# A change to a kernel

A Trainium2 kernel in Tile. Each change is traced through the code before it is run; then its result is given, and at the end why.

## The inputs

From the reference program:

~~~python
D_MODEL = 1024
BATCH = 1
SEQ = 512
DEPTH = 2
CHUNK = 64
N_MIXERS = 2
N_MAMBA = (DEPTH + 1) // 2
N_RWKV = DEPTH // 2
N_VRES = max(N_RWKV - 1, 0)
D_FF = 2816
FFN_HALF = 0.5
NORM_EPS = 1e-6
N_NORMS = 6
M_EXPAND = 2
M_D_INNER = M_EXPAND * D_MODEL
M_HEADDIM = 64
M_HEADS = M_D_INNER // M_HEADDIM
M_GROUPS = 8
M_HPG = M_HEADS // M_GROUPS
M_D_STATE = 128
M_D_CONV = 4
M_CONV_DIM = M_D_INNER + 2 * M_GROUPS * M_D_STATE
M_D_IN_PROJ = M_D_INNER + M_CONV_DIM + M_HEADS
M_DT_MIN = 0.001
M_DT_MAX = 0.1
M_NORM_EPS = 1e-5
R_HEAD = 64
R_HEADS = D_MODEL // R_HEAD
R_DECAY_LORA = 64
R_AAA_LORA = 64
R_MV_LORA = 32
R_GATE_LORA = 128
R_N_SHIFT = 6
R_LNX_EPS = 64e-5
R_L2_EPS = 1e-12
kernel_name = "hybrid_mamba2_rwkv7_macaron_sandwich"
_first_inputs = setup_inputs
_narrow_inputs = setup_inputs
~~~

The reference program's inputs, by name, type and shape:

~~~text
x: float32 [1, 512, 1024]
norms: float32 [2, 6, 1024]
ffn_w_in: float32 [2, 2, 1024, 5632]
ffn_w_out: float32 [2, 2, 2816, 1024]
m_in_proj: float32 [1, 1024, 6176]
m_conv_w: float32 [1, 4, 4096]
m_conv_b: float32 [1, 4096]
m_dt_bias: float32 [1, 32]
m_A_log: float32 [1, 32]
m_D: float32 [1, 32]
m_norm_w: float32 [1, 2048]
m_out_proj: float32 [1, 2048, 1024]
r_mix: float32 [1, 6, 1024]
r_w_rkv: float32 [1, 3, 1024, 1024]
r_w_o: float32 [1, 1024, 1024]
r_w0: float32 [1, 1024]
r_w1: float32 [1, 1024, 64]
r_w2: float32 [1, 64, 1024]
r_a0: float32 [1, 1024]
r_a1: float32 [1, 1024, 64]
r_a2: float32 [1, 64, 1024]
r_v0: float32 [0, 1024]
r_v1: float32 [0, 1024, 32]
r_v2: float32 [0, 32, 1024]
r_g1: float32 [1, 1024, 128]
r_g2: float32 [1, 128, 1024]
r_k_k: float32 [1, 1024]
r_k_a: float32 [1, 1024]
r_r_k: float32 [1, 16, 64]
r_lnx_w: float32 [1, 1024]
r_lnx_b: float32 [1, 1024]
~~~

## The kernel

This version passes the check below. Parts that the changes do not touch are left out, as marked.

~~~python
from contextlib import ExitStack
from itertools import chain
import numpy as np
import concourse.bass as bass
import concourse.bacc as bacc
import concourse.tile as tile
from concourse import mybir
from concourse.bass_utils import run_bass_kernel_spmd
F32 = mybir.dt.float32
F32R = mybir.dt.float32r
I32 = mybir.dt.int32
AF = mybir.ActivationFunctionType
# ... lines 13 to 16 left out
P = 128
T = 512
HT = 256
HALF = (slice(0, 256), slice(256, 512))
SLAB = 1024
D = 1024
KD = D // P
DFF = 2816
KF = DFF // P
EPS = 1e-6
MG = 8
MH = 32
MEPS = 1e-5
# ... lines 30 to 33 left out
V_NW = V_D + 16
V_DT = V_NW + 16
V_AL = V_DT + 1
V_MIX = V_AL + 32
# ... lines 38 to 44 left out
V_END = V_LB + 8
C_ID, C_ONE, C_TRI = 0, 128, 256
C_END = 384
R_SCAN, R_AB, R_G, R_BO, R_CM, R_SEL = 0, 512, 640, 1024, 1152, 1280
R_END = 1536
# ... lines 50 to 55 stand in the diff
        self.loaded, self.parts = [], []
        self.pos = 0
        self.lo_eng = nc.vector
        self.ahead, self.split_ahead = ahead, split_ahead
        self.limit = len(aps)
        self.hold = False
    def _load(self, upto):
        while len(self.loaded) < min(upto + 1, self.limit):
            ap = self.aps[len(self.loaded)]
            n = ap.shape[-1]
            t = self.raw.tile([P, SLAB], F32, tag="raw", name=f"raw{len(self.loaded)}")
            self.nc.sync.dma_start(t[:, :n], ap)
            self.loaded.append((t, n))
    def _split(self, upto):
        while len(self.parts) < min(upto + 1, self.limit):
            i = len(self.parts)
            self._load(i)
            t, n = self.loaded[i]
            hi = self.split.tile([P, SLAB], F32R, tag="whi", name=f"whi{i}")
            lo = self.split.tile([P, SLAB], F32R, tag="wlo", name=f"wlo{i}")
            self.nc.scalar.copy(hi[:, :n], t[:, :n])
            self.lo_eng.tensor_tensor(out=lo[:, :n], in0=t[:, :n], in1=hi[:, :n].bitcast(F32), op=ALU.subtract)
            self.parts.append((hi, lo))
    def pause_after(self, n):
        self.limit = self.pos + n
    def resume(self):
        self.limit = len(self.aps)
        self._load(self.pos + 3)
    def prefetch(self, i=None):
        i = self.pos - 1 if i is None else i
        self._load(i if self.hold else i + self.ahead)
        self._split(i if self.hold else i + self.split_ahead)
    def get(self):
        i = self.pos
        self.pos += 1
        self.prefetch(i)
# ... lines 92 to 97 stand in the diff
        raise NotImplementedError
    def pre_x(self, hf, k):
        t, sl = self.t, HALF[hf]
        if hf == 0:
            if k == 0:
                self.x, self.sqs = [], []
                self.rs = t.slot("rs")
            self.x.append((t.slot("xh", F32R), t.slot("xl", F32R)))
        g = t.vec[:, self.gi * 8 + k: self.gi * 8 + k + 1]
        xh, xl = self.x[k]
        self.nc.scalar.mul(xh[:, sl], t.h[k][:, sl], g)
        t.stt(xl[:, sl], t.h[k][:, sl], g, xh[:, sl].bitcast(F32), ALU.mult, ALU.subtract)
    def ready(self, hf):
        self.sqs.append(self.t.squares(HALF[hf], KD))
# ... lines 112 to 118 stand in the diff
        raise NotImplementedError
class Trunk:
    def __init__(self, ctx, tc, ins, out, plan=("ffn0", "mamba", "ffn1", "ffn2", "rwkv", "ffn3")):
        nc = self.nc = tc.nc
        self.tc, self.ins = tc, ins
        self.const = ctx.enter_context(tc.tile_pool(name="const", bufs=1))
        self.small = ctx.enter_context(tc.tile_pool(name="small", bufs=4))
        self.ps = ctx.enter_context(tc.tile_pool(name="ps", bufs=8, space=PSUM))
        self.dram = ctx.enter_context(tc.tile_pool(name="dram", bufs=1, space=DRAM))
        raw = ctx.enter_context(tc.tile_pool(name="raw", bufs=4))
        split = ctx.enter_context(tc.tile_pool(name="split", bufs=8))
        self.slots = ctx.enter_context(tc.tile_pool(name="slots", bufs=56))
# ... lines 131 to 133 left out
        self.stream = Stream(nc, raw, split, [ap for s in stages for ap in s.slabs()])
        self.h = [self.slot("h") for _ in range(KD)]
        x = ins["x"].rearrange("p (k t) -> p k t", k=KD)
        self.vec = self.const.tile([P, V_END], F32, tag="vec", name="vec")
        self.cst = self.const.tile([P, C_END], F32, tag="cst", name="cst")
        nc.scalar.dma_start(self.vec, ins["vec"])
        for hf in range(2):
            for k in range(KD):
                (nc.scalar if k % 2 else nc.gpsimd).dma_start(self.h[k][:, HALF[hf]], x[:, k, HALF[hf]])
        nc.scalar.dma_start(self.cst, ins["cst"])
        self.ident = self.cst[:, C_ID:C_ID + P]
        self.ones = self.cst[:, C_ONE:C_ONE + P]
        self.tri = self.cst[:, C_TRI:C_TRI + P]
        self.new_rs()
        first = stages[0]
        for hf in range(2):
# ... lines 150 to 158 stand in the diff
        return self.slots.tile([P, T], dtype, tag="s", name=name)
    def bank(self, name):
        return self.ps.tile([P, T], F32, tag="ps", name=name)
    def mm(self, out, lhsT, rhs, start, stop=True):
        self.nc.tensor.matmul(out, lhsT, rhs, start=start, stop=stop, skip_group_check=True)
    def mm3(self, out, w, x, start, stop):
        self.mm(out, w[0], x[0], start, False)
        self.mm(out, w[0], x[1], False, False)
        self.mm(out, w[1], x[0], False, stop)
    def parts(self, t):
        hh, hl = self.slot("hh", F32R), self.slot("hl", F32R)
        self.nc.scalar.copy(hh, t)
        self.nc.vector.tensor_tensor(out=hl, in0=t, in1=hh.bitcast(F32), op=ALU.subtract)
        return hh, hl
    def tt(self, out, a, b, op, eng=None):
        (eng or self.nc.vector).tensor_tensor(out=out, in0=a, in1=b, op=op)
    def stt(self, out, a, s, b, op0, op1):
        self.nc.vector.scalar_tensor_tensor(out=out, in0=a, scalar=s, in1=b, op0=op0, op1=op1)
# ... lines 177 to 191 left out
    def row_sums(self, ssq, nb, acc=None):
        acc = self.rs_bank if acc is None else acc
        for b in range(nb):
            for j, s in enumerate(ssq):
                self.mm(acc[:, b:b + 1], s[:, b * P:(b + 1) * P], self.ones[:, 0:1],
                        start=(b == 0 and j == 0), stop=(j == len(ssq) - 1))
    def row_rstd(self, nb, mean, eps, acc=None):
        acc = self.rs_bank if acc is None else acc
        ms = self.small.tile([P, 32], F32, tag="ms", name="ms")[:, :nb]
        self.nc.vector.tensor_scalar(out=ms, in0=acc[:, :nb], scalar1=mean, scalar2=eps, op0=ALU.mult, op1=ALU.add)
        r = self.small.tile([P, 32], F32, tag="rr", name="rr")[:, :nb]
        self.rsqrt(r, ms)
        return r
    def row_spread(self, r, nb, rb=None):
        rb = self.rs_bank[:, HT:] if rb is None else rb
        for b in range(nb):
            self.mm(rb[:, b * P:(b + 1) * P], r[:, b:b + 1].broadcast_to([P, P]), self.ident, start=(b == 0))
        return rb
    def squares(self, sl, step):
        res = []
        for k in range(KD):
            s2 = self.slot("sq")[:, :HT]
            self.nc.scalar.square(s2, self.h[k][:, sl])
            if k % step:
                self.tt(res[-1], res[-1], s2, ALU.add, self.nc.gpsimd)
# ... lines 217 to 252 stand in the diff
            nc.scalar.square(sq, a)
            if mp in (1, 2):
                self.tt(sqs[hf][0], sqs[hf][0], sq, ALU.add, nc.gpsimd)
            else:
                sqs[hf].append(sq)
            z = self.slot("tg")
            for j in range(2):
                g = self.vec[:, gi * 8 + 2 * mp + j:gi * 8 + 2 * mp + j + 1]
                v = slice(j * HT, (j + 1) * HT)
                nc.vector.tensor_scalar(out=z[:, v], in0=a[:, v], scalar1=g, scalar2=None, op0=ALU.mult)
            tg[hf].append(z)
        def norm(hf):
            self.row_sums([s[:, v] for s in sqs[hf] for v in HALF], 2)
            r = self.row_rstd(2, 1.0 / D / scale ** 2, EPS / scale ** 2)
            yield
            rb = self.row_spread(r, 2)
            for z in tg[hf]:
                v = z.rearrange("p (j t) -> p j t", j=2)
                self.tt(v, v, rb.unsqueeze(1).broadcast_to([P, 2, HT]), ALU.mult)
            yield
            for k in range(KD):
                h = self.h[k][:, HALF[hf]]
                self.tt(h, h, tg[hf][k // 2][:, HALF[k % 2]], ALU.add, nc.gpsimd if k % 2 else nc.vector)
# ... lines 276 to 297 stand in the diff
            step(ha, 2)
# ... lines 299 to 312 stand in the diff
        for k in range(KD):
            for o, w, c in outs:
                self.mm3(o, [a[:, c + k * step: c + k * step + m] for a in w], [a[:, t0:t0 + n] for a in x[k]],
                         first and k == 0, k == KD - 1)
class Output(Stage):
    def __init__(self, t, out):
        self.t, self.nc = t, t.nc
        self.o = out.rearrange("p (k t) -> p k t", k=KD)
    def pre_x(self, hf, k):
        (self.nc.sync if k % 2 else self.nc.scalar).dma_start(self.o[:, k, HALF[hf]], self.t.h[k][:, HALF[hf]])
    def ready(self, hf):
        pass
# ... lines 325 to 331 stand in the diff
        f = {0: 0, 4: 1, 6: 2, 10: 3}[self.gi]
        return [self.t.ins["win"][f, j] for j in range(2 * KF)] + [self.t.ins["wout"][f, j] for j in range(KF)]
    def head(self, hf):
        t = self.t
        if hf == 0:
            self.hw = [t.stream.get() for _ in range(2 * self.HEAD)]
            self.hb, self.hid = [], {}
        banks = [t.bank("head") for _ in range(self.HEAD)]
        self.hb.append(banks)
        for k in range(KD):
            for j in range(self.HEAD):
                for i in range(2):
                    ms = slice(k * P, (k + 1) * P)
                    t.mm3(banks[j][:, HALF[i]], [a[:, ms] for a in self.hw[2 * j + i]],
                          [a[:, HALF[hf]] for a in self.x[k]], k == 0 and i == 0, k == KD - 1)
            yield
    def gate(self, j, sl, n, gu):
# ... lines 349 to 352 left out
        t.tt(g, gu[0], self.rs[:, sl], ALU.mult)
        self.nc.scalar.activation(g, g, AF.Silu)
        t.tt(u, gu[1], self.rs[:, sl], ALU.mult)
        t.tt(self.hid[j][:, sl], g, u, ALU.mult)
    def body(self, nxt):
        t = self.t
        def gates(hf):
# ... lines 360 to 374 stand in the diff
    def slabs(self):
        ins = self.t.ins
        return [ins["mdt"]] + [ins["min"][j] for j in range(48)] + [ins["mout"][j] for j in range(16)]
    def head(self, hf):
        t = self.t
        if hf == 0:
            self.hw = [t.stream.get() for _ in range(3)]
            self.dtb, self.hb = t.bank("dt"), []
        b = t.bank("head")
        self.hb.append(b)
        for k in range(KD):
            x = [a[:, HALF[hf]] for a in self.x[k]]
            t.mm3(self.dtb[:MH, HALF[hf]], [a[:, k * MH:(k + 1) * MH] for a in self.hw[0]], x,
                  k == 0 and hf == 0, k == KD - 1)
            for i in range(2):
                t.mm3(b[:, HALF[i]], [a[:, k * P:(k + 1) * P] for a in self.hw[1 + i]], x,
                      k == 0 and i == 0, k == KD - 1)
            yield
    def softplus(self, out, x, n):
        t, nc = self.t, self.nc
        sm = lambda nm: t.small.tile([P, P], F32, tag="sp_" + nm, name=nm, bufs=1)[:, :n]
        e, s, q, p = sm("e"), sm("s"), sm("q"), sm("p")
        t.stt(e, x, -1.0, x, ALU.mult, ALU.max)
        nc.scalar.activation(e, e, AF.Exp, scale=-1.0)
        nc.vector.tensor_scalar(out=s, in0=e, scalar1=2.0, scalar2=None, op0=ALU.add)
        nc.vector.reciprocal(out=s, in_=s)
        t.tt(s, s, e, ALU.mult)
        t.tt(q, s, s, ALU.mult)
        nc.vector.tensor_scalar(out=p, in0=q, scalar1=1.0 / 17, scalar2=None, op0=ALU.mult)
        for d in (15, 13, 11, 9, 7, 5, 3):
            t.stt(p, p, 1.0 / d, q, ALU.add, ALU.mult)
        t.stt(p, p, 1.0, s, ALU.add, ALU.mult)
        nc.vector.tensor_scalar(out=e, in0=x, scalar1=0.0, scalar2=None, op0=ALU.max)
        t.stt(out, p, 2.0, e, ALU.mult, ALU.add)
    def body(self, nxt):
        t, nc = self.t, self.nc
        vec, rs = t.vec, self.rs
# ... lines 412 to 451 stand in the diff
            nc.scalar.activation(a, raw, AF.Identity, scale=w(3), bias=vec[:, V_CB + ti: V_CB + ti + 1])
            for s in (1, 2, 3):
# ... lines 454 to 506 stand in the diff
                px = t.bank("xT")
                for c in range(2):
                    for q, xf in enumerate((x0, x1)):
                        nc.tensor.transpose(px[:, (2 * c + q) * P:(2 * c + q + 1) * P],
                                            xf[:, (2 * cp + c) * P:(2 * cp + c + 1) * P], t.ident)
                a, b = t.slot("xd"), t.slot("xe")
                v = lambda z: z.rearrange("p (c h d) -> p c h d", c=2, h=4)
                bc = lambda z: z[:, 2 * cp:2 * cp + 2, hs].unsqueeze(3).broadcast_to([P, 2, 4, 64])
                t.tt(v(a), v(px), bc(dt3), ALU.mult)
# ... lines 516 to 530 stand in the diff
            for c in range(3):
                pst = t.bank("dS")
                t.mm(pst[:, :256], bt[:, c * P:(c + 1) * P], xe[c // 2][:, (c % 2) * 256:(c % 2 + 1) * 256], True)
                s = t.slot("S")[:, :256]
                if c == 0:
                    nc.scalar.copy(s, pst[:, :256])
                else:
                    v = lambda z: z.rearrange("p (h d) -> p h d", h=4)
                    t.tt(v(s), v(st[-1]), eend3[:, c, hs].unsqueeze(2).broadcast_to([P, 4, 64]), ALU.mult)
                    t.tt(s, s, pst[:, :256], ALU.add)
                st.append(s)
            yield
            ys, sqs = [], []
            for q, (xf, zf) in enumerate(((x0, z0), (x1, z1))):
                py = t.bank("y")
                for c in range(4):
                    for part in range(2):
                        if part and not c:
                            continue
                        for hh in range(2):
                            hl = 2 * q + hh
# ... lines 552 to 560 stand in the diff
                s2 = t.slot("sq")
# ... lines 562 to 596 stand in the diff
        (w1, a1, g1), (w2a2, g2) = ([ins[n][j] for j in range(c)] for n, c in (("rl1", 3), ("rl2", 2)))
        return k[:6] + [w1] + k[6:] + [a1, w2a2] + r + v + [g1] + [g2] + [ins["rwo"][j] for j in range(8)]
# ... lines 599 to 605 stand in the diff
        self.r = t.row_rstd(2, 1.0 / D, EPS)
    def mix(self, i, sl, xs, ks=range(KD)):
        t, prev = self.t, None
        a, b = max(sl.start, 1), sl.stop
        def split(k, m, x):
            self.nc.scalar.copy(x[0][:, sl], m[:, sl])
            t.tt(x[1][:, sl], m[:, sl], x[0][:, sl].bitcast(F32), ALU.subtract, self.nc.vector if k % 3 == 2 else self.nc.gpsimd)
        for k in ks:
            c, u, m = i * 8 + k, self.u[k], t.slot("xm")
            if len(xs) <= k:
                xs.append((t.slot("xmh", F32R), t.slot("xml", F32R)))
# ... lines 617 to 620 left out
            t.stt(m[:, a:b], u[:, a - 1:b - 1], t.vec[:, V_MIX + c:V_MIX + c + 1], m[:, a:b], ALU.mult, ALU.add)
            if prev:
                split(*prev)
            prev = k, m, xs[k]
            yield
        split(*prev)
    def head(self, hf):
        t = self.t
        sl = HALF[hf]
        if hf == 0:
            self.hw = [t.stream.get() for _ in range(self.HEAD)]
            self.om = t.small.tile([P, 48], F32, tag="om", name="om", bufs=1)
            self.nc.vector.tensor_scalar(out=self.om, in0=t.vec[:, V_MIX:V_MIX + 48], scalar1=-1.0, scalar2=1.0,
                                         op0=ALU.mult, op1=ALU.add)
            self.u = [t.slot("u") for _ in range(KD)]
            self.xk = []
            self.pk = [t.bank("pk") for _ in range(self.HEAD)]
        rb = t.row_spread(self.r, 2, t.bank("rows")[:, :HT])
        mx = self.mix(2, sl, self.xk)
        for k in range(KD):
            t.stt(self.u[k][:, sl], t.h[k][:, sl], t.vec[:, self.gi * 8 + k: self.gi * 8 + k + 1], rb, ALU.mult, ALU.mult)
            next(mx)
            if k:
                self.keys(hf, k - 1)
            yield
        next(mx, None)
        self.keys(hf, KD - 1)
# ... lines 648 to 652 left out
    def body(self, nxt):
        t, nc = self.t, self.nc
        vec = t.vec
# ... lines 656 to 674 left out
        sm = lambda nm, n: t.small.tile([P, n], F32, tag=nm, name=nm, bufs=1)
# ... lines 676 to 681 left out
        t.stream.split_ahead = 3
        t.stream.pause_after(25)
        def col_sums(acc, j, sq, nb, first):
            for b in range(nb):
                c = 2 * (nb * j + b)
                t.mm(acc[:, c:c + 2], sq[:, b * P:(b + 1) * P], sel, first and b == 0)
        def head_rows(out, r, j, nb):
            for b in range(nb):
                for h in range(2):
                    c = 2 * (nb * j + b) + h
                    t.mm(out[h * 64:h * 64 + 64, b * P:(b + 1) * P], r[:, c:c + 1].broadcast_to([P, 64]),
                         t.ident, b == 0)
            return out
        def key_out(i, bank):
            k, sq = t.slot("k"), t.slot("sq")
            nc.scalar.copy(k, bank)
            nc.scalar.activation(sq, bank, AF.Square, scale=ps(i, V_KK))
            nc.sync.dma_start(k_d[i], k)
            return sq
        def project(x):
            o = t.bank("pj")
            t.proj([(o, t.stream.get(), 0)], x, 0, T)
            return o
        def low(out, x, first, last):
            w = t.stream.get()
            for k in range(KD):
                t.mm3(out, [a[:, k * P:(k + 1) * P] for a in w], x[k], first and k == 0, last and k == KD - 1)
# ... lines 709 to 717 stand in the diff
        for i in range(4, 8):
            o = project(self.xk)
            for j in list(sqs):
                col_sums(kacc, j, sqs.pop(j), 4, j == 0)
            step(mx, 5)
# ... lines 723 to 725 left out
        col_sums(kacc, 7, sqs.pop(7), 4, False)
        low(pw, xa, False, True)
        step(mx, 3)
        hid = t.slot("lh")
        nc.scalar.activation(hid[0:64], pw[0:64], AF.Tanh)
        nc.scalar.copy(hid[64:P], pw[64:P])
        wah = t.parts(hid)
        nc.vector.tensor_scalar(out=kss, in0=kacc[:, :64], scalar1=1e-24, scalar2=None, op0=ALU.max)
        kr_n = sm("krn", 64)
        t.rsqrt(kr_n, kss)
        step(mx, 10)
        w2a2 = t.stream.get()
# ... lines 738 to 750 left out
        st, ks = {}, {}
# ... lines 752 to 760 left out
        def decay(i):
            sg, al, e, _ = st[i]
# ... lines 763 to 766 left out
        def operands(i):
            en, al, e, rows = st.pop(i)
            k = ks.pop(i)
            ar = t.stream.split.tile([P, SLAB], F32, tag="whi", name="ars")
# ... lines 771 to 789 left out
        def finish_ops(i, pr):
            ar, bk, e = st[i]
# ... lines 792 to 801 left out
        def keep(i, pm):
            gs = t.slot("gs")
            c4 = lambda z: z.rearrange("p (c t) -> p c t", c=4)
# ... lines 805 to 815 left out
            tm = [t.stream.raw.tile([P, 32, 32], F32, tag="raw", name="tm") for _ in range(2)]
# ... lines 817 to 837 left out
        ident = t.ident
        arb, tz, sb = [], [], []
        def buffers(gq):
            z2 = [t.stream.split.tile([P, SLAB], F32, tag=tag, name="arb") if gq else
                  t.stream.raw.tile([P, SLAB], F32, tag="raw", name="arb") for tag in ("whi", "wlo")]
# ... lines 843 to 851 left out
        def load(cq, gq):
            un = units[cq, gq] = {"ar": [], "bk": []}
            for j in range(2):
                for nm, src in (("ar", ard), ("bk", bkd)):
                    z = t.slot(nm)
                    nc.sync.dma_start(z.rearrange("p (i x) -> p i x", i=2), src[cq, gq, :, 2 * j:2 * j + 2, :])
                    un[nm].append(z)
            for il in range(4):
                for h in range(2):
                    hp = slice(64 * h, 64 * h + 64)
                    nc.sync.dma_start(arb[gq][il][hp].rearrange("p (c h t) -> p c h t", c=2, h=2)[:, :, h, :],
                                      ard[cq, gq, hp, il, :].rearrange("p (c t) -> p c t", c=2))
        def inverses(cq, gq):
            tzz = tz[gq]
            r11 = units[cq, gq]["r11"] = t.slot("r11")
            for c2 in range(2):
                ha = 1 - c2
# ... lines 869 to 874 left out
        def prep(cq, gq):
            un = units[cq, gq]
            ar, bk, bd, tzz = un["ar"], un.pop("bk"), arb[gq], tz[gq]
            un["tz"] = tzz
            gs = []
            g4 = [t.stream.split.tile([P, SLAB], F32, tag="whi" if gq else "wlo", name="G") for _ in range(2)]
# ... lines 881 to 896 left out
            for c2 in range(2):
                hv, ha = slice(c2 * 64, c2 * 64 + 64), slice(64 - c2 * 64, P - c2 * 64)
# ... lines 899 to 931 left out
            bt = []
            for c2 in range(2):
                pb = t.bank("bT")
# ... lines 935 to 941 left out
            pt = t.bank("T12")
# ... lines 943 to 959 left out
        vs, pr = [], None
# ... lines 961 to 963 left out
        for n in range(2 * NP):
# ... lines 965 to 981 left out
            if n < NP:
                pr = o
# ... lines 984 to 997 left out
            if n >= 2 * NP - 2:
                if n == 2 * NP - 2:
                    first = prep(0, 0)
                step(first, 3 if n % 2 else 2)
        for _ in inv:
# ... lines 1003 to 1012 left out
        def advance(cq, gq):
# ... lines 1014 to 1018 left out
            for c2 in range(2):
                n = 2 * cq + c2
                ha, hr = slice(64 - c2 * 64, P - c2 * 64), slice(c2 * 64, c2 * 64 + 64)
# ... lines 1022 to 1031 left out
                xs = t.slot("xs")
# ... lines 1033 to 1057 left out
        xo = []
        g2 = t.stream.get()
        def finish(hf):
            sl = HALF[hf]
            acc = t.bank("vacc")
# ... lines 1063 to 1070 left out
            ms, r = (t.small.tile([P, 32], F32, tag=nm, name=nm) for nm in ("ms", "rr"))
# ... lines 1072 to 1090 left out
        for _ in first:
            pass
        fin = finish(0)
        for j in range(NP - 1):
            if j + 2 < NP:
                load(*us[j + 2])
            if j:
                inverses(*us[j + 1])
            side = prep(*us[j + 1]) if j else second
            for n in advance(*us[j]):
                step(side, n)
                if j >= 4:
                    step(fin)
        t.stream.resume()
        for _ in fin:
            pass
        for i in range(NP):
            xo.append((t.slot("xmh", F32R), t.slot("xml", F32R)))
            split(i, HALF[0])
        def last():
            yield from advance(*us[-1])
            yield from finish(1)
            for k in range(KD):
# ... lines 1114 to 1120 stand in the diff
    a["x"] = f("x")[0].T.reshape(KD, P, T).transpose(1, 0, 2).reshape(P, KD * T)
    a["win"] = f("ffn_w_in").reshape(4, KD, P, 2, KF, P).transpose(0, 4, 3, 2, 1, 5).reshape(4, 2 * KF, P, KD * P)
    a["wout"] = f("ffn_w_out").reshape(4, KF, P, D)
    w = f("m_in_proj")[0]
    a["mdt"] = w[:, 6144:].reshape(KD, P, MH).transpose(1, 0, 2).reshape(P, KD * MH)
    tiles = w[:, :6144].reshape(KD, P, 48, P).transpose(2, 1, 0, 3)
    order = []
# ... lines 1128 to 1134 stand in the diff
    a["vec"] = np.concatenate([
        f("norms").reshape(12, KD, P).transpose(2, 0, 1).reshape(P, 96),
        f("m_conv_w")[0].reshape(4, 32, P).transpose(2, 1, 0).reshape(P, 128),
        col(f("m_conv_b")[0], 32),
        col(np.repeat(f("m_D")[0], 64), 16),
        col(f("m_norm_w")[0], 16),
        dtb,
        np.repeat(f("m_A_log"), P, axis=0),
        f("r_mix")[0].reshape(6, KD, P).transpose(2, 0, 1).reshape(P, 48),
        *[col(f(n)[0].reshape(-1), 8) for n in ("r_w0", "r_a0", "r_k_k", "r_k_a", "r_r_k", "r_lnx_w", "r_lnx_b")],
    ], axis=1)
    sl = lambda v: v.reshape(KD, P, -1).transpose(1, 0, 2).reshape(P, -1)
    z = np.zeros((D, 64), np.float32)
# ... lines 1148 to 1150 left out
    a["rkrv"] = w.reshape(3, KD, P, 8, P).transpose(0, 3, 2, 1, 4).reshape(24, P, KD * P)
    a["rwo"] = f("r_w_o")[0].reshape(8, P, D)
    i, j = np.arange(P)[:, None] % 64, np.arange(P)[None, :] % 64
    one = lambda m: m.astype(np.float32)
    strict, incl, same = one(i < j), one(i <= j), np.kron(np.eye(2), np.ones((64, 64))).astype(np.float32)
# ... lines 1156 to 1164 left out
        np.eye(P, dtype=np.float32), np.ones((P, P), np.float32), np.triu(np.ones((P, P), np.float32)),
# ... lines 1166 to 1178 left out
~~~

## The check

Each version is built for the chip and then run in the instruction-level simulator with its race detector on. The run must end, and the outputs must be finite and agree with the reference within bounds. A version can fail by a data race, a semaphore race, a deadlock, NaN or inf, wrong values, a read of memory that it has not written, or a refusal by the build. The simulator fills memory that was never written with NaN and refuses most reads of bytes that still belong to an earlier tile. Tile gives a tile its slot at its first write; tiles of one tag take their slots in the order in which the code first writes them, while other ready work may be reordered; a deadlock over slots is found when the kernel is built. The race detector takes semaphore waits and drains, with what follows from them, as order. Queue order serves between TensorE's matmuls and transposes, except in the row-tile case below; on another engine it does not order a compute instruction's write after an earlier compute instruction's read, whatever the distance. It also counts as data races, when nothing orders them, two engines on one PSUM bank and 32-partition quadrant, reads included; two matmuls from different row tiles of one tiling mode into one bank and quadrant; and two Pool instructions in which different Q7 cores both read or both write the same 16 partitions, the cores being counted from each operand's start partition. A wait on an engine's compute instruction covers its earlier compute instructions. Most reads of SBUF or PSUM bytes last written under another tensor's name are refused, padding included.

## Change 1, to the kernel above

~~~diff
--- before.py
+++ after.py
@@ -50,6 +50,9 @@
 NP = 8
 DECAY = float(np.exp(-0.5))
 REPS = 64e-5
+def step(g, n=1):
+    for _ in range(n):
+        next(g, None)
 class Stream:
     def __init__(self, nc, raw, split, aps, ahead=6, split_ahead=4):
         self.nc, self.raw, self.split, self.aps = nc, raw, split, aps
@@ -92,6 +95,7 @@
         return self.parts[i]
 class Stage:
     TAIL = 4
+    URGENT = False
     def __init__(self, t, gi, scale):
         self.t, self.nc, self.gi, self.scale = t, t.nc, gi, scale
     def slabs(self):
@@ -112,7 +116,10 @@
     def rms_rows(self, hf):
         t = self.t
         t.row_sums(self.sqs[hf], 2)
-        self.nc.scalar.copy(self.rs[:, HALF[hf]], t.row_spread(t.row_rstd(2, 1.0 / D, EPS), 2))
+        r = t.row_rstd(2, 1.0 / D, EPS)
+        yield
+        self.nc.scalar.copy(self.rs[:, HALF[hf]], t.row_spread(r, 2))
+        yield
     def head(self, hf):
         raise NotImplementedError
     def body(self, nxt):
@@ -150,9 +157,8 @@
             for k in range(KD):
                 first.pre_x(hf, k)
             first.ready(hf)
-            for k, _ in enumerate(first.head(hf)):
-                if hf and k == KD // 2:
-                    first.rms_rows(0)
+            for _ in first.head(hf):
+                pass
         for i, st in enumerate(stages):
             st.body(stages[i + 1] if i + 1 < len(stages) else Output(self, out))
     def slot(self, name, dtype=F32):
@@ -217,36 +223,38 @@
             else:
                 res.append(s2)
         return res
-    def out_phase(self, get, nk, gi, scale, nxt, tail=0, side=None):
+    def out_phase(self, get, nk, gi, scale, nxt, side=None, wide=False):
         nc = self.nc
-        tail = tail or nxt.TAIL
-        acc = [[self.bank(f"acc{hf}{mp}") for mp in range(4)] for hf in range(1 if side else 2)]
+        mps = range(2) if wide else range(4)
+        acc = [[self.bank(f"acc{hf}{mp}") for mp in mps] for hf in range(1 if side and not wide else 2)]
+        side = side or iter(())
         def mm(hf, m, k, w, x):
             o = acc[hf][m // 2][:, (m % 2) * HT:(m % 2 + 1) * HT]
-            ms = slice(m * P, (m + 1) * P)
-            self.mm3(o, [a[:, ms] for a in w], [a[:, HALF[hf]] for a in x], k == 0 and m % 2 == 0, k == nk - 1)
-        for k in range(nk - tail):
-            w = self.stream.get()
-            x = get(k)
-            for m in range(KD):
-                for hf in range(2):
-                    mm(hf, m, k, w, x)
-        ws, xs = [], []
-        for k in range(nk - tail, nk):
-            ws.append(self.stream.get())
+            c = (k % 2 * 4 + m % 4 if wide else m) * P
+            self.mm3(o, [a[:, c:c + P] for a in w], [a[:, HALF[hf]] for a in x], k == 0 and m % 2 == 0, k == nk - 1)
+        slab = lambda k: self.stream.get() if k % 2 == 0 or not wide else ws[-1]
+        ws, xs, last = [], [], []
+        tail = nk if len(acc) == 1 else 0 if wide else nxt.TAIL
+        for k in range(nk):
+            ws.append(slab(k))
             xs.append(get(k))
-            if side:
+            if k < nk - tail:
+                for m in range(2 * len(mps)):
+                    for hf in range(2):
+                        mm(hf, m, k, ws[-1], xs[-1])
+                step(side)
+            elif len(acc) == 1:
                 for m in range(KD):
                     mm(0, m, k, ws[-1], xs[-1])
-                    next(side, None)
-        if side:
-            for _ in side:
-                pass
-            acc.append([self.bank(f"acc1{mp}") for mp in range(4)])
-        def products(hf, mp):
-            for m in (2 * mp, 2 * mp + 1):
-                for i in range(tail):
-                    mm(hf, m, nk - tail + i, ws[i], xs[i])
+                    step(side)
+        for _ in side:
+            pass
+        def products(hf, mps, outer=False):
+            for i in (mps,) if outer else ((mp,) for mp in mps):
+                ms = [m for mp in i for m in (2 * mp, 2 * mp + 1)]
+                ks = range(0 if wide else nk - tail, nk)
+                for m, k in ((m, k) for k in ks for m in ms) if outer else ((m, k) for m in ms for k in ks):
+                    mm(hf, m, k, ws[k], xs[k])
         tg, sqs = [[], []], [[], []]
         def evac(hf, mp):
             a, sq = acc[hf][mp], self.slot("sq")
@@ -276,22 +284,37 @@
                 nxt.pre_x(hf, k)
                 if k % 2:
                     yield
-            nxt.ready(hf)
-            yield
-        def step(g, n=1):
-            for _ in range(n):
-                next(g, None)
+            if nxt.URGENT:
+                nxt.ready(hf)
+            yield
         with self.tc.manual_schedule(engines=ORDERED):
-            for mp in range(4):
-                if not side:
-                    products(0, mp)
+            if wide:
+                for hf in range(2):
+                    for mp in mps:
+                        evac(hf, mp)
+                    acc[hf] += [self.bank(f"acc{hf}{mp}") for mp in (2, 3)]
+                mps, ws[:] = (2, 3), []
+                for k in range(nk):
+                    ws.append(slab(k))
+            elif len(acc) == 1:
+                acc.append([self.bank(f"acc1{mp}") for mp in range(4)])
+            for mp in mps:
+                if tail < nk:
+                    products(0, (mp,))
                 evac(0, mp)
             self.new_rs()
             na = norm(0)
-            for mp in range(4):
-                products(1, mp)
-                step(na, (1, 1, 2, 2)[mp])
-                evac(1, mp)
+            if wide:
+                step(na)
+                products(1, mps, True)
+                step(na, 5)
+                for mp in mps:
+                    evac(1, mp)
+            else:
+                for mp in mps:
+                    products(1, (mp,))
+                    step(na, (1, 1, 2, 2)[mp])
+                    evac(1, mp)
             self.stream.hold = True
             ha, nb = nxt.head(0), norm(1)
             step(na)
@@ -299,14 +322,14 @@
             step(nb)
             step(ha, 2)
             step(nb)
-            for _ in range(4):
+            for _ in range(5):
                 step(ha)
                 step(nb)
-            step(ha)
-            step(nb)
-            for k, _ in enumerate(nxt.head(1)):
-                if k == KD // 2:
-                    nxt.rms_rows(0)
+            if not nxt.URGENT:
+                nxt.ready(0)
+                nxt.ready(1)
+            for _ in nxt.head(1):
+                pass
             self.stream.hold = False
             self.stream.prefetch()
     def proj(self, outs, x, t0, n, m=P, step=P, first=True):
@@ -325,7 +348,7 @@
     def head(self, hf):
         return iter(())
     def rms_rows(self, hf):
-        pass
+        return iter(())
 class Ffn(Stage):
     HEAD = 2
     def slabs(self):
@@ -360,15 +383,19 @@
             for j in range(self.HEAD):
                 b = self.hb[hf][j]
                 self.gate(j, HALF[hf], HT, [b[:, HALF[0]], b[:, HALF[1]]])
+        for _ in self.rms_rows(0):
+            pass
         gates(0)
+        rows = self.rms_rows(1)
         for j in range(self.HEAD, KF):
             gu = []
             for i in range(2):
                 gu.append(t.bank("gu"))
                 t.proj([(gu[i], t.stream.get(), 0)], self.x, 0, T)
-                if j == self.HEAD and i == 0:
-                    self.rms_rows(1)
-                    gates(1)
+                if j == self.HEAD:
+                    step(rows)
+                    if i:
+                        gates(1)
             self.gate(j, slice(0, T), T, gu)
         t.out_phase(lambda k: t.parts(self.hid[k]), KF, self.gi + 1, self.scale, nxt)
 class Mamba(Stage):
@@ -412,40 +439,47 @@
         sm = lambda nm: t.small.tile([P, P], F32, tag="m_" + nm, name=nm, bufs=1)
         rows_d = t.dram.tile([2, MH, T], F32, tag="mrows", name="mrows")
         yn_d = t.dram.tile([2 * MG, P, T], F32, tag="myn", name="myn")
-        self.rms_rows(1)
-        dtr = t.slot("dtr")[:MH]
-        t.tt(dtr, self.dtb[:MH], rs[:MH], ALU.mult)
+        xdt, dt, da, ea, acum, ee, eend = (sm(n) for n in ("xdt", "dt", "da", "ea", "acum", "ee", "eend"))
+        c4 = lambda z: z.rearrange("p (c h) -> p c h", c=4)
+        acum3, ee3, eend3, dt3 = c4(acum), c4(ee), c4(eend), c4(dt)
         raw0 = [t.slot("raw") for _ in range(2)]
-        for i in range(2):
-            for hf in range(2):
-                t.tt(raw0[i][:, HALF[hf]], self.hb[hf][:, HALF[i]], rs[:, HALF[hf]], ALU.mult)
-        nc.vector.tensor_scalar(out=dtr, in0=dtr, scalar1=vec[:MH, V_DT:V_DT + 1], scalar2=None, op0=ALU.add)
-        pt = t.bank("dtT")
-        for c in range(4):
-            nc.tensor.transpose(pt[:, c * MH:(c + 1) * MH], dtr[:, c * P:(c + 1) * P], t.ident[:MH, :MH])
-        xdt, dt, da, ea, acum, ee, eend = (sm(n) for n in ("xdt", "dt", "da", "ea", "acum", "ee", "eend"))
-        nc.vector.tensor_copy(xdt, pt[:, :P])
-        self.softplus(dt, xdt, P)
-        nc.scalar.activation(ea[:, :MH], vec[:, V_AL:V_AL + MH], AF.Exp)
-        c4 = lambda z: z.rearrange("p (c h) -> p c h", c=4)
-        t.stt(c4(da), c4(dt), -1.0, ea[:, :MH].unsqueeze(1).broadcast_to([P, 4, MH]), ALU.mult, ALU.mult)
-        pa = t.bank("acum")
-        t.mm(pa[:, :P], t.tri, da, True)
-        t.mm(pa[:, P:2 * P], t.ones, da, False)
-        nc.vector.tensor_copy(acum, pa[:, :P])
-        t.tt(ee, pa[:, P:2 * P], acum, ALU.subtract)
-        nc.scalar.activation(ee, ee, AF.Exp)
-        nc.scalar.activation(eend, pa[:, P:2 * P], AF.Exp)
-        pr = t.bank("acumr")
-        for c in range(4):
-            t.mm(pr[:MH, c * P:(c + 1) * P], da[:, c * MH:(c + 1) * MH], t.tri, c == 0)
-        ar = t.slot("ar")
-        nc.vector.tensor_copy(ar[:MH], pr[:MH])
-        nc.sync.dma_start(rows_d[0], ar[:MH])
-        er = t.slot("er")
-        nc.scalar.activation(er[:MH], pr[:MH], AF.Exp)
-        nc.sync.dma_start(rows_d[1], er[:MH])
-        acum3, ee3, eend3, dt3 = c4(acum), c4(ee), c4(eend), c4(dt)
+        def times():
+            for _ in self.rms_rows(0):
+                pass
+            rows = self.rms_rows(1)
+            step(rows)
+            yield
+            step(rows)
+            for i in range(2):
+                for hf in range(2):
+                    t.tt(raw0[i][:, HALF[hf]], self.hb[hf][:, HALF[i]], rs[:, HALF[hf]], ALU.mult)
+            dtr = t.slot("dtr")[:MH]
+            t.tt(dtr, self.dtb[:MH], rs[:MH], ALU.mult)
+            nc.vector.tensor_scalar(out=dtr, in0=dtr, scalar1=vec[:MH, V_DT:V_DT + 1], scalar2=None, op0=ALU.add)
+            yield
+            pt = t.bank("dtT")
+            for c in range(4):
+                nc.tensor.transpose(pt[:, c * MH:(c + 1) * MH], dtr[:, c * P:(c + 1) * P], t.ident[:MH, :MH])
+            nc.vector.tensor_copy(xdt, pt[:, :P])
+            self.softplus(dt, xdt, P)
+            nc.scalar.activation(ea[:, :MH], vec[:, V_AL:V_AL + MH], AF.Exp)
+            t.stt(c4(da), c4(dt), -1.0, ea[:, :MH].unsqueeze(1).broadcast_to([P, 4, MH]), ALU.mult, ALU.mult)
+            yield
+            pa, pr = t.bank("acum"), t.bank("acumr")
+            t.mm(pa[:, :P], t.tri, da, True)
+            t.mm(pa[:, P:2 * P], t.ones, da, False)
+            for c in range(4):
+                t.mm(pr[:MH, c * P:(c + 1) * P], da[:, c * MH:(c + 1) * MH], t.tri, c == 0)
+            ar, er = t.slot("ar"), t.slot("er")
+            nc.vector.tensor_copy(ar[:MH], pr[:MH])
+            nc.sync.dma_start(rows_d[0], ar[:MH])
+            nc.scalar.activation(er[:MH], pr[:MH], AF.Exp)
+            nc.sync.dma_start(rows_d[1], er[:MH])
+            nc.vector.tensor_copy(acum, pa[:, :P])
+            t.tt(ee, pa[:, P:2 * P], acum, ALU.subtract)
+            nc.scalar.activation(ee, ee, AF.Exp)
+            nc.scalar.activation(eend, pa[:, P:2 * P], AF.Exp)
+            yield
         def conv(raw, ti):
             a = t.slot("conv")
             w = lambda j: vec[:, V_CW + ti * 4 + j: V_CW + ti * 4 + j + 1]
@@ -454,53 +488,33 @@
                 t.stt(a[:, s:], raw[:, :T - s], w(3 - s), a[:, s:], ALU.mult, ALU.add)
             nc.scalar.activation(a, a, AF.Silu)
             return a
-        def project(g):
-            res = []
-            for s in range(3):
-                if g == 0 and s == 0:
-                    raws = raw0
-                else:
-                    raws = []
-                    for i in range(2):
-                        o = t.bank("pj")
-                        t.proj([(o, t.stream.get(), 0)], self.x, 0, T)
-                        r = t.slot("raw")
-                        t.tt(r, o, rs, ALU.mult)
-                        raws.append(r)
-                        if i == 0:
-                            yield None
-                for i, r in enumerate(raws):
-                    if s == 0:
-                        res.append(conv(r, 16 + 8 * i + g))
-                    elif s == 1:
-                        res.append(conv(r, 2 * g + i))
-                    else:
-                        nc.scalar.activation(r, r, AF.Silu)
-                        res.append(r)
-                yield None
-            yield res
+        rows, erows = {}, {}
+        def load(g):
+            rows[g], erows[g] = [], []
+            for h in range(4 * g, 4 * g + 4):
+                for i, lst in ((0, rows), (1, erows)):
+                    lst[g].append(t.slot("row"))
+                    nc.sync.dma_start(lst[g][-1], rows_d[i, h:h + 1, :].broadcast_to([P, T]))
         def ssd(g, Bf, Cf, x0, x1, z0, z1):
             heads = range(4 * g, 4 * g + 4)
             hs = slice(4 * g, 4 * g + 4)
-            rows, erows = [], []
-            for h in heads:
-                r, e = t.slot("row"), t.slot("erow")
-                nc.sync.dma_start(r, rows_d[0, h:h + 1, :].broadcast_to([P, T]))
-                nc.sync.dma_start(e, rows_d[1, h:h + 1, :].broadcast_to([P, T]))
-                rows.append(r)
-                erows.append(e)
-            pb = t.bank("BT")
+            rw, er = rows.pop(g), erows.pop(g)
+            v4 = lambda z: z.rearrange("p (c i) -> p c i", c=4)
+            pb, pcb = t.bank("BT"), t.bank("CB")
             for c in range(4):
                 nc.tensor.transpose(pb[:, c * P:(c + 1) * P], Bf[:, c * P:(c + 1) * P], t.ident)
-            bt = t.slot("bt")
-            nc.scalar.copy(bt, pb)
-            pcb = t.bank("CB")
             for c in range(4):
                 cs = slice(c * P, (c + 1) * P)
                 t.mm(pcb[:, cs], Bf[:, cs], Cf[:, cs], c == 0)
-            cb = t.slot("cb")
-            v4 = lambda z: z.rearrange("p (c i) -> p c i", c=4)
+            bt, cb = t.slot("bt"), t.slot("cb")
+            nc.scalar.copy(bt, pb)
             t.tt(v4(cb), v4(pcb), t.tri.unsqueeze(1).broadcast_to([P, 4, P]), ALU.mult)
+            for hl, h in enumerate(heads):
+                r = rw[hl]
+                for c in range(4):
+                    nc.vector.tensor_scalar(out=r[:, c * P:(c + 1) * P], in0=r[:, c * P:(c + 1) * P],
+                                            scalar1=acum3[:, c, h:h + 1], scalar2=0.0, op0=ALU.subtract, op1=ALU.min)
+                nc.scalar.activation(r, r, AF.Exp)
             yield
             xd, xe = [], []
             for cp in range(2):
@@ -516,15 +530,8 @@
                 t.tt(v(b), v(a), bc(ee3), ALU.mult, nc.gpsimd)
                 xd.append(a)
                 xe.append(b)
-            for hl, h in enumerate(heads):
-                r = rows[hl]
-                for c in range(4):
-                    nc.vector.tensor_scalar(out=r[:, c * P:(c + 1) * P], in0=r[:, c * P:(c + 1) * P],
-                                            scalar1=acum3[:, c, h:h + 1], scalar2=0.0, op0=ALU.subtract, op1=ALU.min)
-                t.tt(erows[hl], erows[hl], Cf, ALU.mult, nc.gpsimd)
-            for r in rows:
-                nc.scalar.activation(r, r, AF.Exp)
-            for r in rows:
+            for r, e in zip(rw, er):
+                t.tt(e, e, Cf, ALU.mult, nc.gpsimd)
                 t.tt(r, r, cb, ALU.mult)
             yield
             st = []
@@ -552,9 +559,9 @@
                             o = py[64 * hh:64 * hh + 64, c * P:(c + 1) * P]
                             if part == 0:
                                 t.mm(o, xd[c // 2][:, (c % 2) * 256 + hl * 64:(c % 2) * 256 + hl * 64 + 64],
-                                        rows[hl][:, c * P:(c + 1) * P], c == 0, c == 0)
+                                     rw[hl][:, c * P:(c + 1) * P], c == 0, c == 0)
                             else:
-                                t.mm(o, st[c - 1][:, hl * 64:hl * 64 + 64], erows[hl][:, c * P:(c + 1) * P], False)
+                                t.mm(o, st[c - 1][:, hl * 64:hl * 64 + 64], er[hl][:, c * P:(c + 1) * P], False)
                 y = t.slot("y")
                 t.stt(y, xf, vec[:, V_D + 2 * g + q: V_D + 2 * g + q + 1], py, ALU.mult, ALU.add)
                 t.tt(y, y, zf, ALU.mult, nc.gpsimd)
@@ -562,35 +569,56 @@
                 nc.scalar.square(s2, y)
                 ys.append(y)
                 sqs.append(s2)
-                yield
+            if g + 1 < MG:
+                load(g + 1)
             t.tt(sqs[0], sqs[0], sqs[1], ALU.add, nc.gpsimd)
             yield
             ga = t.bank("g_acc")
             t.row_sums([sqs[0]], 4, ga)
-            rb = t.row_spread(t.row_rstd(4, 1.0 / 256, MEPS, ga), 4, t.bank("g_rb"))
+            r = t.row_rstd(4, 1.0 / 256, MEPS, ga)
+            yield
+            rb = t.row_spread(r, 4, t.bank("g_rb"))
             for q in range(2):
                 nw = vec[:, V_NW + 2 * g + q: V_NW + 2 * g + q + 1]
                 t.stt(ys[q], ys[q], nw, rb, ALU.mult, ALU.mult)
                 nc.sync.dma_start(yn_d[2 * g + q], ys[q])
             yield
-        prev = None
-        for g in range(MG + 1):
-            cur = None
-            if g < MG:
-                for cur in project(g):
-                    if prev is not None:
-                        next(prev, None)
-            if prev is not None:
-                for _ in prev:
+        back, o, feats = times(), None, {0: list(raw0)}
+        for n in range(2, 6 * MG + 1):
+            g, s = divmod(n - 1, 6)
+            last, o = o, None
+            if n < 6:
+                o = t.bank("pj")
+                t.proj([(o, t.stream.get(), 0)], self.x, 0, T)
+                step(back)
+            if last is not None:
+                r = t.slot("raw")
+                t.tt(r, last, rs, ALU.mult)
+                feats[g].append(r)
+            if s == 5:
+                for i in (4, 5):
+                    nc.scalar.activation(feats[g][i], feats[g][i], AF.Silu)
+                for _ in back:
                     pass
-            prev = ssd(g, *cur) if cur is not None else None
+                if g == 0:
+                    load(0)
+                back = ssd(g, *feats.pop(g))
+                feats[g + 1] = []
+            if n >= 6:
+                step(back)
+                if n < 6 * MG:
+                    o = t.bank("pj")
+                    t.proj([(o, t.stream.get(), 0)], self.x, 0, T)
+            for i in {2: (), 3: (0, 1)}.get(n, {1: (0, 1), 3: (2, 3)}.get(s, ())):
+                feats[g][i] = conv(feats[g][i], 16 + 8 * i + g if i < 2 else 2 * g + i - 2)
         def get(k):
             y = t.slot("yn")
             nc.sync.dma_start(y, yn_d[k])
             return t.parts(y)
-        t.out_phase(get, 2 * MG, self.gi + 1, self.scale, nxt)
+        t.out_phase(get, 2 * MG, self.gi + 1, self.scale, nxt, side=back, wide=True)
 class Rwkv(Stage):
     HEAD = 4
+    URGENT = True
     def slabs(self):
         ins = self.t.ins
         k, r, v = ([ins["rkrv"][8 * m + j] for j in range(8)] for m in range(3))
@@ -599,7 +627,7 @@
     def pre_x(self, hf, k):
         pass
     def rms_rows(self, hf):
-        pass
+        return iter(())
     def ready(self, hf):
         t = self.t
         t.row_sums(t.squares(HALF[hf], 2), 2)
@@ -709,9 +737,6 @@
         xw, xa, x, xv, xg = [], [], [], [], []
         allt = slice(0, T)
         mx = chain(self.mix(1, allt, xw), self.mix(4, allt, xa), self.mix(0, allt, x))
-        def step(g, n=1):
-            for _ in range(n):
-                next(g, None)
         sqs = {i: key_out(i, self.pk[i]) for i in range(4)}
         kacc = t.bank("kacc")
         pw = t.bank("lora")
@@ -1114,7 +1139,7 @@
                 t.h[k] = t.slot("h")
                 nc.sync.dma_start(t.h[k], h_d[k])
             t.stream.split_ahead = 4
-        t.out_phase(lambda k: xo[k], KD, self.gi + 1, self.scale, nxt, tail=KD, side=last())
+        t.out_phase(lambda k: xo[k], KD, self.gi + 1, self.scale, nxt, side=last())
 def layouts(inputs):
     f = lambda n: np.asarray(inputs[n])
     a = {}
@@ -1128,7 +1153,7 @@
     for g in range(MG):
         order += [32 + g, 40 + g, 16 + 2 * g, 17 + 2 * g, 2 * g, 2 * g + 1]
     a["min"] = tiles[order].reshape(48, P, KD * P)
-    a["mout"] = f("m_out_proj")[0].reshape(16, P, D)
+    a["mout"] = f("m_out_proj")[0].reshape(8, 2, P, 2, T).transpose(3, 0, 2, 1, 4).reshape(16, P, D)
     col = lambda v, n: v.reshape(n, P).T
     dtb = np.zeros((P, 1), np.float32)
     dtb[:MH, 0] = f("m_dt_bias")[0]
~~~

### Trace

1. Hunks in order.
- `step` moves to module level; `Stage.URGENT` is added.
- `rms_rows` becomes a generator (`rs_bank`, `rs`). `Trunk.__init__` no longer calls it, and Output and Rwkv return `iter(())`.
- `out_phase` gains `wide`: two banks per half first, then two more, with slabs of 2 k × 4 m. `ws`/`xs` now hold every k.
- `ready` leaves `norm` unless the stage is URGENT.
- The Ffn body calls `rms_rows` itself.
- The Mamba body gains `times()`, `load(g)` and a flat loop over n; `ssd` gets new yields; the output phase gets `side=back, wide=True`.
- Rwkv drops its local `step` and `tail=KD`.
- `mout` is laid out anew.

2. Is the `mout` layout consistent with the indices? `reshape(8, 2, P, 2, T).transpose(3, 0, 2, 1, 4)` gives slab 8·half + j, with columns parity·512 + c. The read is `c = (k % 2 * 4 + m % 4 if wide else m) * P`. For k=5, m=6 that is slab half 1, j=2, column (4+2)·128=768, which is parity 1 and model column 512+256=768=6·128. `slab(k)` gets only on even k, so 8+8=16 gets match `range(16)`. This closes.

3. Accumulation. In the first loop k=0, m=0 starts bank 0 and m=1 does not, so m=1 finds its bits clear and overwrites, as the Trainium skill's PSUM page states for a second group after one `first_mm`. In `products(1, (2,3), True)` the order is k-outer: m=4 starts, m=5 not, m=6 starts bank 3, m=7 not, then k=1 adds everywhere. `acc[hf] += [...]` puts the new banks at indices 2 and 3, which `acc[hf][m // 2]` reads for m=4..7. No later start clears an open group.

4. Non-wide paths. Ffn: side is `iter(())`, two halves, tail=TAIL, so k<nk−4 runs both halves and `products` covers `range(nk - tail, nk)` with `ws[k]` now indexed absolutely. Rwkv: `len(acc)==1`, tail=nk=8, `mm(0,...)` per k; then the second half's banks are appended, `tail < nk` is false, and `products(1, (mp,))` covers 0..7. Correct.

5. Norm steps. `norm` has yields after rstd, after the spread, four in pre_x and one last: seven. na gets 1+5 (wide) or 1+1+2+2, then one more: seven. nb gets 2+5=7. ha gets 2+2+5=9, enough for eight. Rwkv is URGENT, so `ready(0)` runs in na's seventh step, before `ha` first steps, and `self.r` exists. Others call `ready(0)` and `ready(1)` after nb has finished, so h is final. `self.x` is complete by na's sixth step.

6. `rs` writers. Ffn: `rms_rows(0)` is drained, then `gates(0)`; at j=2, i=0 the sums, at i=1 the spread and copy, then `gates(1)`, then `gate` over T. Mamba: at n=2 the first `times` step writes half 0 and the sums of half 1; at n=3 `step(back)` writes half 1, raw0 and dtr before `t.tt(r, last, rs, ALU.mult)`. All writes precede reads in code order, so Tile's tracking applies.

7. Flat loop by hand. n=2: o is slab 2, no conv. n=3: append gives index 2, conv of (0,1) on raw0. n=4: index 3, conv (2,3). n=5: index 4. n=6: index 5, Silu on 4 and 5, `times` drained, `load(0)`, `back = ssd(0)`, one step, then slab 6. n=7: feats[1][0]. Middle n=27: divmod(26,6)=(4,2), so index 2 of group 4. n=48: (7,5), ssd(7) created, stepped once, no projection. `order` is B, C, x0, x1, z0, z1, which matches the conv indices 16+8i+g and 2g+i−2.

8. `ssd` has six yields and is stepped at n=6g+6..6g+11, so it is done before its replacement. `load(g+1)` runs in step 4, and `rows.pop(g+1)` in the next group. `rows_d` is written in `times` before `load(0)`. ssd(7) has one step before the output phase; `step(side)` at k=0..4 gives steps 2..6, so `yn_d[14]` and `yn_d[15]` are written at k=4, before `get(14)`. `if g + 1 < MG` stops a ninth load.

9. Banks, eight in all. Mamba start: dtb, two heads and rs_bank are 4; n=2 adds o, n=3 another (6), then the heads free. n=5 holds at most the new o, last, acum and acumr beside dead ones. Wide loop: four accumulators, leaving four for ssd, which needs two y banks or g_acc and g_rb; the old rs_bank is dead after `times`. Later, four new banks and rs_bank make 5, after the evacuations. No cycle.

10. Slots, 56. Main loop: h 8, x 16, rs 1, rows and erows 8, features up to 10, xd/xe 4, S 3, y and sq 4: about 54, and not all coincide. `load(g+1)` may wait for the old rows, whose readers stand earlier. Wide end: h 8, xs 32, tg 6, sq about 4, so about 50. The 16 pre_x slots come in `step(na, 5)`, after `products(1, mps, True)` has read the xs, so waiting for them cannot close a loop.

11. Split slabs, eight per tag. In the second pass B0..B7 all stay live from `products(0, (2,))` to `products(1)`. Getting B4..B7 with `split_ahead` 4 also emits splits of the next stage's C0..C3, now inside `manual_schedule(engines=ORDERED)`. C0 needs B0's slot, freed by `products(1)`, which on PE follows `row_sums`, which needs `nc.scalar.square` of `evac(0, 2)`, written after C0's `nc.scalar.copy`. Is that a cycle? It is one if ScalarE keeps program order in the block. ORDERED is defined among left-out lines, so this is undecided. If only TensorE is held to code order, ready squares pass the waiting copy and no cycle exists.

12. Evidence around it: Rwkv also keeps eight slabs live with splits ahead, but gets them outside the block, so it does not decide. The k-outer order of `products(1, mps, True)` frees B0 first, and C0..C3 then flow before `nxt.head(0)`, whose four gets under `hold` add no split. If DVE is ordered but ScalarE is not, the low-part subtract delays evacuation, yet the first matmul of PE's `row_sums` needs only ScalarE and GpSimd, so that too ends.

13. Operands: GpSimd ops touch only SBUF (`e` with Cf, `b`, sqs among them); PSUM inputs go to DVE or ScalarE, one per instruction. Reads of `rw`, `er` and `feats` follow writes under the same tiles. These close.

14. Weighing: indices, accumulation, order of writers, banks and slots all close. The riskiest new access is C0's split inside the ordered block; the k-outer loop `for k in ks for m in ms` releases its slot, provided ScalarE is not pinned. No printed line pins it, so a pass is forecast, with a build deadlock as the main alternative.

Verdict before the run: it passes the check (chance of passing: 64 in 100).

### Result

The version deadlocked.

~~~text
DeadlockException: Deadlock detected!
Tile whi131_7270 (needed by I-7272, InstTensorCopy from kernel.py::79) is waiting for a slot of tag 'whi' of pool 'split' (bufs=8); all of that tag's slots are held by whi123_6954, whi124_7020, whi125_7086, whi126_7152, whi127_7246, whi128_7252, whi129_7258, whi130_7264.
Tile raw135_7280 (needed by I-7281, InstDMACopy from kernel.py::70) is waiting for a slot of tag 'raw' of pool 'raw' (bufs=4); all of that tag's slots are held by raw131_7256, raw132_7262, raw133_7268, raw134_7274.
If the tiles on a line above must be live at the same time, raise bufs= for their tag or give some of them another tag.
  line 1199, in kernel: with tile.TileContext(nc) as tc, ExitStack() as ctx:
~~~

## Trying a fix

Step 11 found it: whi131 is its C0, the next Ffn's first slab; whi123 to whi130 are B0 to B7. ScalarE evidently keeps order. raw135 waits behind raw131 to raw134, whose splits are stuck. The second pass must stop splitting at B7; `pause_after` does that.

~~~diff
--- before.py
+++ after.py
@@ -295,6 +295,8 @@
                     acc[hf] += [self.bank(f"acc{hf}{mp}") for mp in (2, 3)]
                 mps, ws[:] = (2, 3), []
+                self.stream.pause_after(nk // 2)
                 for k in range(nk):
                     ws.append(slab(k))
+                self.stream.resume()
             elif len(acc) == 1:
                 acc.append([self.bank(f"acc1{mp}") for mp in range(4)])
~~~

At the pause `pos` is 123, so the limit is 131 and the gets split only through whi130. `resume` loads raw131 to raw134, exactly four buffers, and splits nothing. Under `hold`, `nxt.head(0)` splits them after both `evac(1, mp)` calls and `products(1, mps, True)`, so B0's slot can come free. Slots count about 50 of 56. The main risk is a value or race fault in the Mamba loop that the build deadlock hid. Chance of passing: 77 in 100.

The patched version passed the check.

The pass confirms that stopping the splits at slab 130 clears the build deadlock and that the check finds no second fault behind it; the patched version was not run on a chip. It cures the fault: no split inside the block now needs a slab's slot that stands to be freed behind it. It gives up splitting the next stage's four slabs ahead: `nxt.head(0)` now does that under `hold`. A `prefetch()` after `products(1, mps, True)` may be another place for these splits. "ScalarE evidently keeps order" is a guess: ORDERED is left out.

## Why change 1 failed

The deciding rule, from the slot rule of the check and the code: in an ordered block a tile split ahead must not need a slot that only work written later there frees, where that work in turn needs something behind the tile's copy, unless its copy may be passed.

Before the change the output phase took its slabs ahead of the block. For Ffn and Mamba the `TAIL` of 4 held slabs plus `split_ahead` of 4 made exactly eight. Inside the block, `hold` kept the gets of `nxt.head(0)` from splitting ahead.

On a chip. The build stops while the instructions are being ordered, so no program exists and nothing reaches a chip.

The trace in hindsight. Step 11 had the right slabs and the right cycle, then left it "undecided". Step 14 turned that into a forecast of a pass: "No printed line pins it". Nothing printed freed ScalarE either, so nine tiles for eight slots should have weighed more.

Step 12 is false for this build where it says "C0..C3 then flow": `products(1, mps, True)` could free slab 123 only once it had started, and the build found that it could not.

Printed lines pointed the other way. The passing kernel sets `self.stream.hold = True` before `nxt.head(0)` and calls `prefetch()` only after both heads, and all its gets for the output phase stand before the block. The change was the first to call `get` with splitting ahead inside it. Step 12 noted Rwkv's position but drew no warning from it.

To carry over. When a change moves stream gets into a manually ordered block, count the tiles held plus those split ahead against `bufs`. If the sum is larger, check whether the freeing work stands behind the waiting copy, and count an unprinted engine list as a risk.
